# A change to a kernel

A Trainium2 kernel in raw Bass. Each change is traced through the code before it is run; then its result is given, and at the end why.

## The inputs

From the reference program:

~~~python
D_MODEL = 1024
BATCH = 1
SEQ = 256
DEPTH = 2
SSM_GROUP = 16
SSM_GROUPS = 32
SSM_WIDTH = SSM_GROUP * SSM_GROUPS
SSM_STATE = 64
N_HEADS = 8
HEAD_DIM = 64
V_DIM = 2 * HEAD_DIM
QK_WIDTH = N_HEADS * 2 * HEAD_DIM
ATTN_WIDTH = N_HEADS * V_DIM
Q_BLOCK = 128
ROPE_THETA = 10000.0
IN_COLS = SSM_WIDTH + 2 * QK_WIDTH + ATTN_WIDTH + 2 * D_MODEL
SPLITS = [SSM_WIDTH,
          SSM_WIDTH + QK_WIDTH,
          SSM_WIDTH + 2 * QK_WIDTH,
          SSM_WIDTH + 2 * QK_WIDTH + ATTN_WIDTH,
          SSM_WIDTH + 2 * QK_WIDTH + ATTN_WIDTH + D_MODEL]
D_FF = 2816
N_EXPERTS = 8
TOP_K = 2
N_DENSE = (DEPTH + 1) // 2
N_MOE = DEPTH // 2
EPS = 1e-6
SUBLN_EPS = 1e-5
kernel_name = 'hybrid_s5_diffattn_moe_trunk'
~~~

The reference program's inputs, by name, type and shape:

~~~text
x: float32 [1, 256, 1024]
positions: int32 [1, 256]
mix_norm: float32 [2, 1024]
w_in: float32 [2, 1024, 5632]
ssm_lambda_re: float32 [2, 32, 64]
ssm_lambda_im: float32 [2, 32, 64]
ssm_log_dt: float32 [2, 32]
ssm_b_re: float32 [2, 32, 64, 16]
ssm_b_im: float32 [2, 32, 64, 16]
ssm_c_re: float32 [2, 32, 16, 64]
ssm_c_im: float32 [2, 32, 16, 64]
ssm_d: float32 [2, 32, 16]
w_glu: float32 [2, 512, 512]
b_glu: float32 [2, 512]
lambda_q1: float32 [2, 64]
lambda_k1: float32 [2, 64]
lambda_q2: float32 [2, 64]
lambda_k2: float32 [2, 64]
subln: float32 [2, 128]
w_proj_ssm: float32 [2, 512, 1024]
w_proj_attn: float32 [2, 1024, 1024]
w_out: float32 [2, 1024, 1024]
ffn_norm: float32 [2, 1024]
dense_w_gate: float32 [1, 1024, 2816]
dense_w_up: float32 [1, 1024, 2816]
dense_w_down: float32 [1, 2816, 1024]
router_w: float32 [1, 1024, 8]
moe_w_gate: float32 [1, 8, 1024, 2816]
moe_w_up: float32 [1, 8, 1024, 2816]
moe_w_down: float32 [1, 8, 2816, 1024]
final_norm: float32 [1024]
~~~

## The kernel

This version passes the check below. Parts that the changes do not touch are left out, as marked.

~~~python
import math
from contextlib import ExitStack
import numpy as np
import concourse.bass as bass
from concourse import mybir
F32 = mybir.dt.float32
F32R = mybir.dt.float32r
BF16 = mybir.dt.bfloat16
I32 = mybir.dt.int32
U32 = mybir.dt.uint32
ALU = mybir.AluOpType
ACT = mybir.ActivationFunctionType
AX_X = mybir.AxisListType.X
P = 128
SEQ, D, DEPTH = 256, 1024, 2
NT = SEQ // P
# ... lines 17 to 22 left out
HEADS, HD = 8, 64
SCALE = HD ** -0.5
FF, EXPERTS = 2816, 8
# ... lines 26 to 31 left out
MAX_ROUNDS = EXPERTS + 3
# ... lines 33 to 37 left out
SEG = 33
# ... lines 39 to 60 left out
FFN_SLOTS = [("g", 0), ("u", 0)]
# ... lines 62 to 65 left out
NB = 6
ROUND_SLOTS = [(w, 0, h) for w in "gu" for h in range(2)]
# ... lines 68 to 116 left out
for _l in range(DEPTH):
    TR += [(_l, "h1", g) for g in range(4)]
    for _s in range(SEG):
        for _w, _h in mixer_mid(_s) + mixer_tail(_s):
            if _w in ("wT", "o", "oT"):
                TR.append((_l, _w, _h))
            if _w in ("qkT", "mT"):
                TR += [(_l, _w, 2 * _h), (_l, _w, 2 * _h + 1)]
    TR += [(_l, "h2", g) for g in range(4)]
# ... lines 126 to 132 stand in the diff
    ctx = ExitStack()
    with ctx:
        here = [(nc.sbuf_base + 63) // 64 * 64]
        def at(name, shape, dt, addr):
            return nc.alloc_sbuf_tensor_at(name, list(shape), dt, offset=addr)
# ... lines 138 to 150 left out
        def sem(name):
            return ctx.enter_context(nc.semaphore(name))
# ... lines 153 to 191 left out
        oss = sb("o_stat", [P, 2])
        oms = sb("o_mean", [P, 2])
        ors = sb("o_rstd", [P, 2])
        wpow = sb("turn_dve", [P, 8, 4])
        wpowp = sb("turn_pool", [P, 8, 4])
        a_q, a_k, a_v = room(8192), room(8192), room(8192)
# ... lines 198 to 205 left out
        xn = at("x_normed", [P, NT, D], F32, a_v)
# ... lines 207 to 228 left out
        wT = at("attn_wT", [P, 384], F32, a_att + 3072)
        osq = sb("o_square_out", [P, 256])
        osb = at("o_tok", [P, 256], F32, a_att + 4608)
# ... lines 232 to 234 left out
        act_t = at("act_ff", [P, 2 * SEQ], F32, a_q)
        sg = at("silu_g", [P, 2 * SEQ], F32, a_q + 2048)
        aTh = at("actT_hi", [P, 2, 2, SEQ], F32R, a_u)
        aTl = at("actT_lo", [P, 2, 2, SEQ], F32R, a_yh)
        hsh = at("hsT_hi", [P, KD, P], F32R, a_k)
        hsl = at("hsT_lo", [P, KD, P], F32R, a_k + 4096)
        moe_act = at("eact_tok", [P, 512], F32, a_q)
        moe_sg = at("esilu_g", [P, 512], F32, a_q + 2048)
        bTh = at("eactT_hi", [P, 2, 4, P], F32R, a_hT)
        bTl = at("eactT_lo", [P, 2, 4, P], F32R, a_hT + 4096)
# ... lines 245 to 250 stand in the diff
        ST = at("selectT", [P, SEQ], F32R, a_att + 1024)
        gfin = at("final_gain", [P, D], F32, a_u)
        outt = at("out_tok", [P, NT, D], F32, a_k)
        mp = [a_tab]
        def rt(name, shape, dt=F32):
            a = mp[0]
            mp[0] += size(shape, dt)
            return at(name, shape, dt, a)
        rw = rt("router_w", [P, KD, EXPERTS])
        rwh = rt("router_w_hi", [P, KD, EXPERTS], F32R)
        rwl = rt("router_w_lo", [P, KD, EXPERTS], F32R)
        lgT = rt("logits_by_expert", [P, SEQ])
        lg = rt("logits", [P, NT, 8])
        top = rt("top8", [P, NT, 8])
        topi = rt("top8_at", [P, NT, 8], U32)
        topf = rt("top_at_f", [P, NT, 8])
        five = rt("per_expert", [P, 1 + 2 * NT, 8])
# ... lines 268 to 272 left out
        g1 = rt("gate_first", [P, NT])
        g2 = rt("gate_second", [P, NT])
        M = rt("chosen", [P, NT, 8])
        below = rt("below", [P, P])
        ones = rt("ones", [P, P])
        cnt = rt("expert_counts", [P, 8])
        over = rt("over", [P, 8])
        overc = rt("over_cum", [P, 8])
        ohr = rt("over_round", [P, 3, 8])
        prod = rt("over_prod", [P, 3, 1 + 2 * NT, 8])
        picked = rt("over_picked", [P, 3, 1 + 2 * NT])
        placeR = rt("round_place", [P, NT, 12])
        gateR = rt("round_gate", [P, NT, 12])
        eF = rt("round_expert_f", [P, 12])
        eI = rt("round_expert", [P, 12], I32)
        rF = rt("rounds_f", [P, 1])
        rI = rt("rounds", [P, 1], I32)
# ... lines 290 to 295 stand in the diff
            a = sp_[0]
            sp_[0] += size(shape, dt)
            return at(name, shape, dt, a)
# ... lines 299 to 319 left out
        def bank(b):
            return PS[:, b, :]
        s_raw = [sem(f"raw_landed{p}") for p in range(NR)]
        s_hi, s_lo, s_used = sem("w_hi_ready"), sem("w_lo_ready"), sem("w_used")
        s_x0, s_set, s_cols, s_c, s_b = sem("x_landed"), sem("rows_landed"), sem("columns_landed"), sem("c_landed"), sem("b_landed")
        s_gf, s_rw, s_out = sem("final_gain_landed"), sem("router_landed"), sem("out_stored")
        s_pool, s_dve, s_actc = sem("pool_step"), sem("dve_step"), sem("act_step")
        s_const = sem("constants_ready")
        s_ang, s_trig, s_dt = sem("angles_ready"), sem("trig_ready"), sem("dt_ready")
        s_tabp, s_prep = sem("turns_by_pool"), sem("c_scaled")
        s_ss, s_rstd, s_xn = sem("norm_sum"), sem("norm_rstd_ready"), sem("x_normed_ready")
        s_tr, s_thi = sem("tr_written"), sem("tr_hi_taken")
        s_trf = [sem("tr_free_even"), sem("tr_free_odd")]
        s_acc, s_accA, s_accV = sem("acc_written"), sem("acc_taken_act"), sem("acc_taken_dve")
        s_rope = sem("roped")
        s_bu, s_buf, s_scan, s_rot = sem("bu_written"), sem("bu_taken"), sem("scanned"), sem("turned_back")
        s_yc, s_yv = sem("y_products"), sem("y_taken")
# ... lines 337 to 343 stand in the diff
        s_lg, s_route = sem("exp_second_ready"), sem("routed")
        s_M = sem("choices_ready")
# ... lines 346 to 351 stand in the diff
        GU0 = NJ
        USED0, USED_ROUND = 2 * USED_MIX + USED_FFN, SEG - NB
        def used(seg, i, r=None):
# ... lines 355 to 360 left out
            if seg == 1:
                kind, j = FFN_SLOTS[i]
                if kind == "u":
                    return s_gu, j + 1
                return s_used, USED_MIX + sum(1 for k in range(i + 1) if FFN_SLOTS[k][0] != "u")
            if i in LAST_UP:
                return s_gu, r * NB + (GU0 + LAST_UP.index(i) + 1)
# ... lines 368 to 373 left out
        def freed(n, r=None):
            if r is None:
                return s_trf[n % 2], n // 2 + 1
            return s_trf[n % 2], r * (R_TR // 2) + (n // 2 + 1)
# ... lines 378 to 392 left out
        def act_split(act, seg, i, r=None, ahead=False):
# ... lines 394 to 405 left out
            elif seg == 3 or i < NW:
                if seg:
                    act.wait_ge(*used(seg - 1, i - NW + SEG))
            else:
                act.wait_ge(*used(seg, i - NW))
            nc.scalar.activation(split_of(seg, i)[0], raw_of(seg, i), ACT.Copy).then_inc(s_hi, 1)
        def dve_split(dve, seg, i, r=None, ahead=False):
            dve.wait_ge(s_hi, nslot(seg, i + (SEG + 1 if ahead else 1), r))
            h, l_ = split_of(seg, i)
            nc.vector.tensor_tensor(l_, raw_of(seg, i), h.bitcast(F32), ALU.subtract).then_inc(s_lo, 1)
        def split_ahead(split, eng, seg, i):
            if i + AHEAD < SEG:
                split(eng, seg, i + AHEAD)
            elif seg < 2:
                split(eng, seg + 1, i + AHEAD - SEG)
        def parts(seg, i, k):
            return [a.rearrange("p (k n) -> p k n", k=k) for a in split_of(seg, i)]
        def round_split(split, eng, i, r):
            n = i + RAHEAD
            split(eng, 3, n % SEG, r, ahead=n >= SEG)
        class Own:
# ... lines 427 to 430 left out
                self.n += 1
            def settle(self):
                if self.r is None:
# ... lines 434 to 439 stand in the diff
            stream = t["stream"]
            def load(seg, i, src, r=None, ahead=False):
                if seg < 3:
                    before = seg * SEG + before_in(RAW_POS, i)
                    if before >= 0:
                        sp.wait_ge(s_lo, before + 1)
                elif r is PROLOGUE:
                    sp.wait_ge(s_lo, 3 * SEG + before_in(RAW_POS, i) + 1)
                else:
                    sp.wait_ge(s_lo, nslot(3, before_in(ROUND_POS, i) + (SEG + 1 if ahead else 1), r))
                sp.dma_start(raw_of(seg, i), src).then_inc(landed(seg, i, 0)[0], 16)
            sp.dma_start(x[:, :, :], t["x"].rearrange("(t p) d -> p t d", p=P)).then_inc(s_x0, 16)
            def load_s5(l):
                sp.dma_start(Bst[:, :, :, :], t["s5_b"][l]).then_inc(s_b, 16)
                sp.dma_start(Craw[:, :, :, :], t["s5_c"][l]).then_inc(s_c, 16)
            sp.wait_ge(s_cols, 16)
            sp.wait_ge(s_set, 32)
            for seg in range(3):
                for i in range(SEG):
                    load(seg, i, stream[seg * SEG + i])
# ... lines 460 to 463 left out
            def round_src(i, e):
                return stream[bass.ds(e * SEG + (3 * SEG + i), 1), :, :].rearrange("o p n -> (o p) n")
            for i in range(LOADED):
# ... lines 467 to 472 stand in the diff
                e = sp.value_load(eI[0:1, bass.ds(r, 1)], min_val=0, max_val=EXPERTS - 1)
                for i in range(LOADED, SEG):
                    load(3, i, round_src(i, e), r)
                e = sp.value_load(eI[0:1, bass.ds(r + 1, 1)], min_val=0, max_val=EXPERTS - 1)
                for i in range(ahead):
                    load(3, i, round_src(i, e), r, ahead=True)
            with sp.Fori(0, rounds - 1) as r:
# ... lines 480 to 482 left out
            for q in range(NT):
                sp.wait_ge(s_fin, q + 1)
                sp.dma_start(o[:, q, :], outt[:, q, :]).then_inc(s_out, 16)
            sp.wait_ge(s_out, 16 * NT)
# ... lines 487 to 516 left out
        def _(pool):
# ... lines 518 to 521 left out
            own.do(nc.gpsimd.affine_select(out=ident[:, :], in_=ident[:, :], compare_op=ALU.not_equal, fill=1.0,
                                           base=0, pattern=[[-1, P]], channel_multiplier=1))
            own.do(nc.gpsimd.affine_select(out=maskb[:, :], in_=maskb[:, :], compare_op=ALU.is_ge, fill=NEG,
                                           base=0, pattern=[[-1, P]], channel_multiplier=1))
# ... lines 526 to 534 left out
            for l in range(DEPTH):
                pool.wait_ge(s_trig, 3)
                if l == 1:
                    pool.wait_ge(s_xn, 2)
# ... lines 539 to 544 left out
                for s in range(SEG):
# ... lines 546 to 565 left out
                    if 0 <= s - 17 < HEADS:
                        rms_power(HEADS * l + s - 16, oms, oss, ors, 2, 1.0 / P, SUB_EPS, s_osq, s_ors)
                rms_power(2 + 2 * l, mean, stat, rstd, NT, 1.0 / D, EPS, s_ss, s_rstd)
            own.do(nc.gpsimd.memset(below[:, :], 1.0))
            own.do(nc.gpsimd.iota(iotai[:, :], pattern=[[1, P]], base=0, channel_multiplier=0))
            own.settle()
            own.do(nc.gpsimd.memset(ones[:, :], 1.0))
            own.do(nc.gpsimd.tensor_copy(iota128[:, :], iotai[:, :]))
# ... lines 574 to 579 stand in the diff
            own = Own(act, s_actc)
            act.dma_start(cols[:, :], t["columns"]).then_inc(s_cols, 16)
            act.dma_start(rows_[:, :], t["rows"].to_broadcast([P, 4 * DEPTH * HD + HD // 2])).then_inc(s_set, 16)
            act.dma_start(posi[:, :], t["positions"]).then_inc(s_set, 16)
            def norm_sums(row_tile=None):
                for q in range(NT):
                    if row_tile:
                        row_tile(q)
                    i = nc.scalar.activation(outsq[:, q, :], x[:, q, :], ACT.Square, accum_out=stat[:, q:q + 1])
# ... lines 589 to 605 left out
            def norm_hi(l, which):
                for g in range(4):
                    n = TR_AT[l, ("h1", "h2")[which], g]
                    act.wait_ge(s_tr, n + 1)
                    for kk in range(2):
                        k = 2 * g + kk
                        i = nc.scalar.activation(hTh[:, k, :], bank(4 + n % 2)[:, kk * 256:(kk + 1) * 256], ACT.Copy,
                                                 scale=gains[:, which, l, k:k + 1])
                        if kk:
                            i.then_inc(s_thi, 1)
            for l in range(DEPTH):
# ... lines 617 to 619 left out
                for s in range(SEG):
                    if s == 2:
                        for q in range(2):
                            act.wait_ge(s_acc, 2 * B0 + q + 1)
                            nc.scalar.activation(uT[:, 2 * q:2 * q + 2, :],
                                                 bank(q).rearrange("p (c n) -> p c n", c=2), ACT.Copy).then_inc(s_accA, 1)
# ... lines 626 to 632 left out
                    if s in (12, 14):
                        b = 5 + (s - 12) // 2
                        for q in range(NT):
                            act.wait_ge(s_acc, 2 * (B0 + b) + q + 1)
                            nc.scalar.activation(v[:, q, (b - 5) * 512:(b - 4) * 512],
                                                 bank(2 * PAIR_OF[b] + q), ACT.Copy).then_inc(s_accA, 1)
                    if s in (16, 18, 20, 22):
# ... lines 640 to 643 left out
                        for q in range(NT):
                            act.wait_ge(s_acc, 2 * (B0 + b) + q + 1)
                            nc.scalar.activation(dst[:, q, ((b - 7) % 2) * 512:((b - 7) % 2 + 1) * 512],
                                                 bank(q), ACT.Tanh, scale=0.5).then_inc(s_accA, 1)
                    if 0 <= s - 18 < HEADS:
                        h = s - 18
                        n = TR_AT[l, "oT", h]
                        act.wait_ge(s_tr, n + 1)
                        act.wait_ge(s_rot, CHUNKS * l + 5 + h // 4)
# ... lines 653 to 679 stand in the diff
                    if ke is not None:
                        act.wait_ge(s_yg, (CT + 1) * l + ke + 1)
                        nc.scalar.activation(ySh[:, ke, :], uT[:, ke, :], ACT.Copy, scale=0.5).then_inc(s_ygh, 1)
                    if s in (6, 8, 10, 12):
                        b = (s - 4) // 2
                        dst = qT if b < 3 else kT
                        for q in range(NT):
                            n = TR_AT[l, "qkT", 2 * b + q]
                            act.wait_ge(s_tr, n + 1)
# ... lines 689 to 701 stand in the diff
                        if h:
                            act.wait_ge(s_tr, TR_AT[l, "wT", h - 1] + 1)
                        for q in range(NT):
                            n, off = (q + 1) * P, q * P
                            for c in range(2):
                                src = bank(2 + c)[:, (1 - q) * 256:(1 - q) * 256 + n]
                                i = nc.scalar.activation(prob[:, c, off:off + n], src, ACT.Exp, scale=SCALE,
                                                         bias=nb[:, 2 * q + c:2 * q + c + 1],
                                                         accum_out=sm[:, 2 * q + c:2 * q + c + 1])
                        i.then_inc(s_ex, 1)
                    if s == 23:
                        act.wait_ge(s_yg, (CT + 1) * (l + 1))
                        nc.scalar.activation(ySh[:, :, :], uT[:, :, :], ACT.Copy, scale=0.25).then_inc(s_ygh, 1)
                    if s in (28, 30):
                        for g in (s - 28, s - 27):
                            n = TR_AT[l, "mT", g]
                            act.wait_ge(s_tr, n + 1)
                            nc.scalar.activation(hTh[:, 2 * g:2 * g + 2, :],
                                                 bank(4 + n % 2).rearrange("p (k n) -> p k n", k=2), ACT.Copy,
                                                 scale=0.5).then_inc(s_thi, 1)
                norm_sums(lambda q: act.wait_ge(s_accV, ACCV_L * (l + 1) - (NT - 1) + q))
                if l == 1:
                    act.dma_start(rw[:, :, :], t["router_w"].rearrange("(c p) e -> p c e", p=P)).then_inc(s_rw, 16)
                    act.dma_start(gfin[:, :], t["final_norm"].rearrange("(o d) -> o d", o=1).to_broadcast([P, D])).then_inc(s_gf, 16)
                norm_hi(l, 1)
                if l == 0:
                    for j in range(NJ):
# ... lines 729 to 737 left out
                        nc.scalar.activation(aTh[:, j % 2], act_t[:, :].rearrange("p (k n) -> p k n", k=2),
                                             ACT.Copy).then_inc(s_thi, 1)
                    for i in range(SEG - AHEAD, SEG):
                        split_ahead(act_split, act, 1, i)
                    act.wait_ge(s_xn, 3)
                    norm_sums()
            act.wait_ge(s_rw, 16)
            nc.scalar.activation(rwh[:, :, :], rw[:, :, :], ACT.Copy).then_inc(s_rwh, 1)
            for i in range(RAHEAD):
                act_split(act, 3, i, PROLOGUE)
            def hs_hi(b, g):
                for kk in range(4):
                    k = 4 * g + kk
                    i = nc.scalar.activation(hsh[:, k, :], b[:, kk * P:(kk + 1) * P], ACT.Copy,
                                             scale=gains[:, 1, 1, k:k + 1])
# ... lines 753 to 755 left out
            for g in range(2):
                n = TR_AT[1, "hs", g]
                act.wait_ge(s_tr, n + 1)
# ... lines 759 to 761 left out
            with act.Fori(0, rounds) as r:
                def written(name):
                    n = TR0 + ROUND_TR.index(name)
                    act.wait_ge(s_tr, r * R_TR + (n + 1))
                    return bank(4 + n % 2)
                def act_hi(j):
                    b, n = written(f"act{j}"), block_width(j)
                    nc.scalar.activation(bTh[:, j % 2, 0:n // P, :], b[:, 0:n].rearrange("p (k n) -> p k n", n=P),
                                         ACT.Copy).then_inc(s_thi, 1)
                for i in range(SEG):
# ... lines 772 to 781 left out
                    if i in LAST_UP:
                        j = LAST_UP.index(i)
                        n = block_width(j)
                        act.wait_ge(s_gu, r * NB + (GU0 + j + 1))
                        act.wait_ge(s_act, r * NB + (GU0 + j))
                        nc.scalar.activation(moe_sg[:, 0:n], bank(2 + 4 * (j % 2))[:, 0:n], ACT.Silu).then_inc(s_sg, 1)
                act.wait_ge(s_used, r * USED_ROUND + (USED0 + USED_ROUND))
                for c in range(2):
                    nc.scalar.activation(ysh[:, c * 512:(c + 1) * 512], bank(c), ACT.Copy).then_inc(s_ysh, 1)
            act.wait_ge(s_xn, 6)
            norm_sums()
        @block.vector
        def _(dve):
            own = Own(dve, s_dve)
            V = nc.vector
            def norm(n):
# ... lines 798 to 800 left out
                i.then_inc(s_xn, 1)
# ... lines 802 to 889 left out
            def lo_of(dst, src, hi, scale, n, last=True):
                i = V.scalar_tensor_tensor(dst, src, scale, hi.bitcast(F32), ALU.mult, ALU.subtract)
                if last:
                    i.then_inc(s_trf[n % 2], 1)
# ... lines 894 to 902 left out
            def rope(l, b, q):
                blk = BLOCK_COUNT * l + b
                dve.wait_ge(s_acc, 2 * blk + q + 1)
                if b > 1 and q == 0:
                    dve.wait_ge(s_tr, TR_AT[l, "qkT", 2 * (b - 1) + 1] + 1)
# ... lines 908 to 942 left out
            for l in range(DEPTH):
# ... lines 944 to 946 left out
                for s in range(SEG):
                    kt, ke = GELU_FROM.get(s), GELU_TO.get(s)
                    if kt is not None:
                        dve.wait_ge(s_yc, CHUNKS * l + 2 * kt + 2)
# ... lines 951 to 956 stand in the diff
                        own.do(V.reciprocal(rs[:, :], sm[:, :]))
                        own.settle()
# ... lines 959 to 974 left out
                    if 0 <= s - 18 < HEADS:
                        h = s - 18
                        n = TR_AT[l, "oT", h]
                        thi[0] += 1
# ... lines 979 to 984 stand in the diff
                                               ALU.add, ALU.mult).then_inc(s_yg, 1)
                    if 0 <= s - 15 < HEADS:
                        h = s - 15
                        dve.wait_ge(s_sc, HEADS * l + h + 1)
                        own.do(V.tensor_reduce(mx[:, 0:2], PS[:, 2:4, 256:384], AX_X, ALU.max))
# ... lines 990 to 995 stand in the diff
                                               ALU.mult, ALU.subtract).then_inc(s_ygl, 1)
                    if l == 0 and s < 3:
# ... lines 998 to 1059 left out
                if l == 0:
# ... lines 1061 to 1087 left out
                    i.then_inc(s_xn, 1)
                    dve.wait_ge(s_xn, 3)
# ... lines 1090 to 1093 left out
            def select():
                own.settle()
                for q in range(NT):
                    i = V.tensor_scalar(S[:, q, :], iota128[:, :], pcol[:, q:q + 1], None, ALU.is_equal)
                    if q:
                        i.then_inc(s_S, 1)
# ... lines 1100 to 1102 left out
            dve.wait_ge(s_tr, n + 1)
            V.tensor_copy(lgT[0:EXPERTS, :], bank(4 + n % 2)[0:EXPERTS, 0:SEQ]).then_inc(s_trf[n % 2], 1)
            n = TR_AT[1, "logits", 0]
            dve.wait_ge(s_tr, n + 1)
            V.tensor_copy(lg[:, :, :], bank(4 + n % 2)[:, 0:16].rearrange("p (t e) -> p t e", t=NT)).then_inc(s_trf[n % 2], 1)
            dve.wait_ge(*freed(n))
# ... lines 1109 to 1136 left out
            dve.wait_ge(s_tr, n + 1)
            own.do(V.scalar_tensor_tensor(placed[:, :, :].rearrange("p t e -> p (t e)"), bank(4 + n % 2)[:, 0:16], 1.0,
                                          M[:, :, :].rearrange("p t e -> p (t e)"), ALU.add, ALU.mult))
            V.tensor_copy(cnt[:, :], bank(4 + n % 2)[:, 16:24]).then_inc(s_trf[n % 2], 1)
            dve.wait_ge(*freed(n))
# ... lines 1142 to 1177 left out
            V.tensor_copy(rI[:, :], rF[:, :]).then_inc(s_route, 1)
# ... lines 1179 to 1191 left out
            own.do(V.memset(ST[:, :].bitcast(F32), 0.0))
# ... lines 1193 to 1201 left out
            base = own.n
            THI0 = thi[0]
            with dve.Fori(0, rounds) as r:
                own.r = r
# ... lines 1206 to 1212 stand in the diff
                    t, n = hi_taken(f"act{j}"), block_width(j)
                    V.tensor_tensor(bTl[:, j % 2, 0:n // P].rearrange("p k n -> p (k n)"), bank(4 + t % 2)[:, 0:n],
                                    bTh[:, j % 2, 0:n // P].rearrange("p k n -> p (k n)").bitcast(F32),
                                    ALU.subtract).then_inc(s_trf[t % 2], 1)
# ... lines 1217 to 1233 stand in the diff
                        act_lo(4)
                    if i == 30:
                        hs_lo(hi_taken("hs0"), 0)
                    if i == 31:
                        act_lo(5)
                        hs_lo(hi_taken("hs1"), 1)
                    if i in LAST_UP[:5] or i == 28:
                        j = LAST_UP.index(i) if i in LAST_UP else 5
                        n = block_width(j)
                        dve.wait_ge(s_sg, r * NB + (GU0 + j + 1))
                        if j == 5:
                            dve.wait_ge(s_tr, r * R_TR + (TR0 + ROUND_TR.index("act4") + 1))
                        V.tensor_tensor(moe_act[:, 0:n], moe_sg[:, 0:n], bank(3 + 4 * (j % 2))[:, 0:n], ALU.mult).then_inc(s_act, 1)
                for c in range(2):
                    dve.wait_ge(s_ysh, r * 2 + (c + 1))
                    V.tensor_tensor(ysl[:, c * 512:(c + 1) * 512], bank(c), ysh[:, c * 512:(c + 1) * 512].bitcast(F32),
# ... lines 1250 to 1255 stand in the diff
            for q in range(NT):
                V.scalar_tensor_tensor(outt[:, q, :], x[:, q, :], rstd[:, q:q + 1], gfin[:, :], ALU.mult,
                                       ALU.mult).then_inc(s_fin, 1)
        @block.tensor
        def _(pe):
            mm = nc.tensor.matmul
            def mm3(out, lh, ll, rh, rl, start, stop):
                mm(out, lh, rh, start=start, stop=False)
                mm(out, ll, rh, start=False, stop=False)
                return mm(out, lh, rl, start=False, stop=stop)
            def tr_bank(n):
                if n >= 2:
                    pe.wait_ge(*freed(n - 2))
                return bank(4 + n % 2)
            def tr_bank_r(r, name):
                n = TR0 + ROUND_TR.index(name)
                pe.wait_ge(*freed(n - 2, r))
                return bank(4 + n % 2)
            def transposes(dst, srcs):
                for k, s in enumerate(srcs):
                    i = nc.tensor.transpose(dst[:, k * P:(k + 1) * P], s, ident[:, :])
                i.then_inc(s_tr, 1)
# ... lines 1278 to 1281 left out
            def between(l, todo):
                for what, h in todo:
                    if what == "scores":
                        if h == 0:
                            acc_free(l, 5)
                            pe.wait_ge(*freed(TR_AT[l, "qkT", 9]))
                        else:
                            pe.wait_ge(s_ex, HEADS * l + h)
                        for c in range(2):
                            for q in (1, 0):
                                n, off = (q + 1) * P, (1 - q) * 256
                                mm(bank(2 + c)[:, off:off + n], qT[c * 64:(c + 1) * 64, h, q * P:(q + 1) * P],
                                   kT[c * 64:(c + 1) * 64, h, 0:n], start=(q == 1), stop=False)
                                i = mm(bank(2 + c)[:, off + q * P:off + n], identb[:, :], maskb[:, :],
                                       start=False, stop=(q == 0))
                        i.then_inc(s_sc, 1)
                    elif what == "wT":
                        b = tr_bank(TR_AT[l, "wT", h])
                        pe.wait_ge(s_w, HEADS * l + h + 1)
                        transposes(b, [prob[:, 0, k * P:(k + 1) * P] for k in range(3)])
                    elif what == "o":
                        b = tr_bank(TR_AT[l, "o", h])
                        pe.wait_ge(*freed(TR_AT[l, "wT", h]))
                        if h == 0:
                            pe.wait_ge(s_accA, ACCA_L * l + 6)
                        vh = [v[:, q, h * P:(h + 1) * P] for q in range(NT)]
                        mm(b[:, 0:P], wT[:, 0:P], vh[0], start=True, stop=False)
                        mm(b[:, P:2 * P], wT[:, P:2 * P], vh[0], start=False, stop=False)
# ... lines 1310 to 1316 stand in the diff
                            b = tr_bank(TR_AT[l, "qkT", 2 * h + q])
                            pe.wait_ge(s_rope, 8 * l + 2 * (h - 1) + q + 1)
                            src = ropeA if q == 0 else ropeC
                            transposes(b, [src[:, k * P:(k + 1) * P] for k in range(4)])
                    elif what == "bu":
# ... lines 1322 to 1328 left out
                        mm(bank(6)[:, 0:256], Bst[rows, 0, kt, :], uT[rows, kt, :], start=True, stop=False)
                        mm(bank(6)[:, 256:512], Bst[rows, 1, kt, :], uT[rows, kt, :], start=False, stop=True).then_inc(s_bu, 1)
# ... lines 1331 to 1355 left out
            for l in range(DEPTH):
                seg = 2 * l
                pe.wait_ge(s_xn, 1 if l == 0 else 4)
                to_T(l, "h1", xn)
                for s in range(SEG):
# ... lines 1361 to 1363 left out
                    if h == 0:
                        if before:
                            acc_free(l, before[-1], q=0)
                        if blk == PA0:
                            pe.wait_ge(s_ex, HEADS * (l + 1))
                    if blk == U_BLOCK:
                        pe.wait_ge(*freed(TR_AT[l, "h1", 2 * h + 1]))
# ... lines 1371 to 1374 left out
                    if blk == PA0:
                        pe.wait_ge(*freed(TR_AT[l, "oT", 3 + 4 * h]))
                    if blk == WO0:
                        pe.wait_ge(*freed(TR_AT[l, "mT", 1 + 2 * h]))
# ... lines 1379 to 1416 left out
                pe.wait_ge(s_xn, 2 + 3 * l)
                to_T(l, "h2", xn)
                if l:
                    pe.wait_ge(*freed(TR_AT[l, "h2", 3]))
                if l == 0:
                    def gate_up2(j):
                        for n, what in enumerate("gu"):
# ... lines 1424 to 1428 left out
                            for c in range(2):
                                cs = slice(c * P, (c + 1) * P)
                                for k in range(KD):
                                    if (j, n, c, k % 2) == (0, 0, 0, 0):
                                        pe.wait_ge(*freed(TR_AT[0, "h2", k // 2]))
# ... lines 1434 to 1457 left out
            i.then_inc(s_tr, 1)
            b = tr_bank(TR_AT[1, "logits", 0])
            pe.wait_ge(*freed(TR_AT[1, "logitsT", 0]))
# ... lines 1461 to 1463 left out
            i.then_inc(s_tr, 1)
# ... lines 1465 to 1470 left out
            mm(b[:, 16:24], ones[:, :], M[:, 1, :], start=False, stop=True).then_inc(s_tr, 1)
            def gather(b, g):
                for kk in range(4):
                    k = 4 * g + kk
                    for q in range(NT):
                        i = mm(b[:, kk * P:(kk + 1) * P], xn[:, q, k * P:(k + 1) * P], S[:, q, :],
                               start=(kk == 0 and q == 0), stop=(kk == 3 and q == 1))
                i.then_inc(s_tr, 1)
            pe.wait_ge(s_S, 1)
            for g in range(2):
                gather(tr_bank(TR_AT[1, "hs", g]), g)
            pe.wait_ge(*freed(TR_AT[1, "hs", 1]))
            pe.wait_ge(s_route, 1)
            rounds = pe.value_load(rI[0:1, 0:1], min_val=EXPERTS, max_val=MAX_ROUNDS)
            def scatter(r):
                pe.wait_ge(s_ysl, r * 2 + 2)
                for q, c, b in SCATTERS:
                    tk, cs = slice(q * P, (q + 1) * P), slice(c * 512, (c + 1) * 512)
                    mm(bank(b), ST[:, tk], ysh[:, cs], start=True, stop=False)
                    mm(bank(b), ST[:, tk], ysl[:, cs], start=False, stop=True).then_inc(s_scat, 1)
            with pe.Fori(0, rounds) as r:
                def up(i):
                    kind, j, h = ROUND_SLOTS[i]
                    n = block_width(j)
                    if kind == "g" and h == 0:
                        if j == 0:
                            pe.wait_ge(*freed(TR0 - 2, r))
                        elif j == 1:
                            pe.wait_ge(s_scatv, r * 4 + 2)
                        else:
                            pe.wait_ge(s_act, r * NB + (GU0 + j - 1))
                    if (kind, j, h) == ("g", 0, 1):
                        pe.wait_ge(*freed(TR0 - 1, r))
# ... lines 1504 to 1510 left out
                def turn(j):
                    b = tr_bank_r(r, f"act{j}")
                    pe.wait_ge(s_act, r * NB + (GU0 + j + 1))
                    transposes(b, [moe_act[:, k * P:(k + 1) * P] for k in range(block_width(j) // P)])
                def down(i):
# ... lines 1516 to 1520 left out
                    pe.wait_ge(*freed(TR0 + ROUND_TR.index(f"act{j}"), r))
# ... lines 1522 to 1527 left out
                                    stop=(d == NJ - 1 and k == 1))
                    m.then_inc(s_used, 1)
# ... lines 1530 to 1547 stand in the diff
                        up(i)
            scatter(rounds)
def by_chunk(a, n):
# ... lines 1551 to 1569 left out
def ffn_slot(gate, up, down, what):
    kind, j = what
# ... lines 1572 to 1574 left out
def round_slot(gate, up, down, what):
    kind, j, h = what
# ... lines 1577 to 1616 left out
~~~

## The check

Each version is built for the chip and then run in the instruction-level simulator with its race detector on. The run must end, and the outputs must be finite and agree with the reference within bounds. A version can fail by a data race, a semaphore race, a deadlock, NaN or inf, wrong values, a read of memory that it has not written, or a refusal by the build. The simulator fills memory that was never written with NaN and refuses most reads of bytes that still belong to an earlier tile. The race detector takes semaphore waits and drains, with what follows from them, as order. Queue order serves between TensorE's matmuls and transposes, except in the row-tile case below; on another engine it does not order a compute instruction's write after an earlier compute instruction's read, whatever the distance. It also counts as data races, when nothing orders them, two engines on one PSUM bank and 32-partition quadrant, reads included; two matmuls from different row tiles of one tiling mode into one bank and quadrant; and two Pool instructions in which different Q7 cores both read or both write the same 16 partitions, the cores being counted from each operand's start partition. A wait on an engine's compute instruction covers its earlier compute instructions. Most reads of SBUF or PSUM bytes last written under another tensor's name are refused, padding included.

## Change 1, to the kernel above

~~~diff
--- before.py
+++ after.py
@@ -126,7 +126,7 @@
     TR += [] if _l == 0 else [(1, "logitsT", 0), (1, "logits", 0), (1, "places", 0),
                                                                     (1, "hs", 0), (1, "hs", 1)]
 TR_AT = {what: n for n, what in enumerate(TR)}
-ROUND_TR = ["ST0", "ST1"] + [f"act{j}" for j in range(NB - 1)] + ["hs0", f"act{NB - 1}", "hs1"]
+ROUND_TR = ["ST", "idx"] + [f"act{j}" for j in range(NB - 1)] + ["hs0", f"act{NB - 1}", "hs1"]
 def block_width(j):
     return 512 if j < NB - 1 else FF - 512 * (NB - 1)
 def trunk(nc, t):
@@ -245,6 +245,7 @@
         rawx = at("w_raw_more", [P, 1, SLOT], F32, a_tab + 8192)
         whx = [at("w_hi_more0", [P, 1, SLOT], F32R, a_rr), at("w_hi_more1", [P, 1, SLOT], F32R, a_tab + 16384)]
         wlx = [at("w_lo_more0", [P, 1, SLOT], F32R, a_rr + 8192), at("w_lo_more1", [P, 1, SLOT], F32R, a_tab + 24576)]
+        xg = at("x_gathered", [P, D], F32, a_q + 4096)
         ysh = at("y_slots_hi", [P, D], F32R, a_yh)
         ysl = at("y_slots_lo", [P, D], F32R, a_yl)
         S = at("select", [P, NT, P], F32, a_att)
@@ -290,6 +291,8 @@
         iota128 = rt("iota128", [P, P])
         iotai = rt("iota_int", [P, P], I32)
         pcol = rt("place_now", [P, NT])
+        tok = rt("token_number", [P, NT])
+        idx = rt("slot_token", [P, 1], U32)
         gcol = rt("gate_now", [P, NT])
         sp_ = [a_k]
         def su(name, shape, dt=F32):
@@ -337,7 +340,7 @@
         s_gsq, s_gin, s_gth, s_yg, s_ygh, s_ygl = (sem("gelu_square"), sem("gelu_inner"), sem("gelu_tanh_ready"),
                                                    sem("gelu_ready"), sem("yS_hi_ready"), sem("yS_lo_ready"))
         s_sc, s_nb, s_ex, s_w = sem("scores_written"), sem("exp_bias_ready"), sem("exp_ready"), sem("attn_w_ready")
-        s_osq, s_ors = sem("o_squared"), sem("o_rstd_ready")
+        s_osq, s_ors, s_on = sem("o_squared"), sem("o_rstd_ready"), sem("o_normed")
         s_m = sem("m_ready")
         s_alo = sem("actT_lo_ready")
         s_gu, s_sg, s_act = sem("gate_up_written"), sem("silu_ready"), sem("act_ready")
@@ -346,6 +349,7 @@
         s_rwh, s_rwl = sem("router_w_hi_ready"), sem("router_w_lo_ready")
         s_S, s_ysh, s_ysl, s_scat, s_scatv = sem("select_ready"), sem("y_hi_ready"), sem("y_lo_ready"), sem("scattered"), sem("scatter_taken")
         s_fin = sem("out_ready")
+        s_tok, s_xd, s_xg = sem("token_numbers_ready"), sem("x_rows_stored"), sem("x_gathered_landed")
         R_TR = len(ROUND_TR)
         TR0 = len(TR)
         USED_MIX, USED_FFN = 15, 2 * NJ
@@ -434,6 +438,7 @@
                     self.eng.wait_ge(self.s, self.n)
                 else:
                     self.eng.wait_ge(self.s, self.r * self.per + self.n)
+        rows_d = nc.dram_tensor("x_normed_rows", (SEQ, D), F32, kind="Internal").ap()
         block = ctx.enter_context(nc.Block())
         @block.sync
         def _(sp):
@@ -467,6 +472,8 @@
                 if i == NRAW:
                     sp.wait_ge(s_m, 4)
                 load(3, i, stream[3 * SEG + i], PROLOGUE)
+            sp.wait_ge(s_xn, 5)
+            sp.dma_start(rows_d.rearrange("(t p) d -> p t d", p=P), xn[:, :, :]).then_inc(s_xd, 16)
             sp.wait_ge(s_route, 1)
             rounds = sp.value_load(rI[0:1, 0:1], min_val=EXPERTS, max_val=MAX_ROUNDS)
             def load_round(r, ahead):
@@ -574,6 +581,17 @@
             own.do(nc.gpsimd.tensor_copy(iota8[:, :], iotai[:, 0:8]))
             nc.gpsimd.affine_select(out=below[:, :], in_=below[:, :], compare_op=ALU.is_gt, fill=0.0,
                                     base=0, pattern=[[1, P]], channel_multiplier=-1).then_inc(s_const, 1)
+            own.settle()
+            for q in range(NT):
+                nc.gpsimd.iota(iotai[:, q:q + 1], pattern=[[1, 1]], base=q * P, channel_multiplier=1).then_inc(s_tok, 1)
+            pool.wait_ge(s_tok, NT)
+            nc.gpsimd.tensor_copy(tok[:, :], iotai[:, 0:NT]).then_inc(s_tok, 1)
+            pool.wait_ge(s_xd, 16)
+            for r in range(MAX_ROUNDS):
+                n = TR0 + r * R_TR + ROUND_TR.index("idx")
+                pool.wait_ge(*freed(n))
+                nc.gpsimd.indirect_dma_start(xg[:, :], None, rows_d[:, :], bass.IndirectOffsetOnAxis(ap=idx[:, 0:1], axis=0)).then_inc(s_xg, 16)
+            pool.wait_ge(s_xg, 16 * MAX_ROUNDS)
             rms_power(5, mean, stat, rstd, NT, 1.0 / D, EPS, s_ss, s_rstd)
         @block.scalar
         def _(act):
@@ -653,27 +671,16 @@
                         nc.scalar.activation(yBh[:, h, :], bank(4 + n % 2)[:, 0:256], ACT.Copy,
                                              scale=subg[:, l:l + 1]).then_inc(s_thi, 1)
                     if 0 <= s - 17 < HEADS:
-                        n = TR_AT[l, "o", s - 17]
-                        act.wait_ge(s_tr, n + 1)
+                        act.wait_ge(*freed(TR_AT[l, "o", s - 17]))
                         for q in range(NT):
-                            i = nc.scalar.activation(osq[:, q * P:(q + 1) * P], bank(4 + n % 2)[:, q * P:(q + 1) * P],
-                                                     ACT.Square, accum_out=oss[:, q:q + 1])
+                            i = nc.scalar.activation(osq[:, q * P:(q + 1) * P], osb[:, q * P:(q + 1) * P], ACT.Square,
+                                                     accum_out=oss[:, q:q + 1])
                         i.then_inc(s_osq, 1)
                     kt, ke = GELU_FROM.get(s), GELU_TO.get(s)
                     if kt is not None:
                         act.wait_ge(s_yv, CT * l + kt + 1)
                         nc.scalar.activation(gel[:, kt, :], uT[:, kt, :], ACT.Square).then_inc(s_gsq, 1)
                     split_ahead(act_split, act, seg, s)
-                    if 0 <= s - 17 < HEADS:
-                        h = s - 17
-                        n = TR_AT[l, "o", h]
-                        act.wait_ge(s_ors, HEADS * l + h + 1)
-                        if h:
-                            act.wait_ge(s_tr, TR_AT[l, "oT", h - 1] + 1)
-                        for q in range(NT):
-                            i = nc.scalar.activation(osb[:, q * P:(q + 1) * P], bank(4 + n % 2)[:, q * P:(q + 1) * P],
-                                                     ACT.Copy, scale=ors[:, q:q + 1])
-                        i.then_inc(s_trf[n % 2], 1)
                     if kt is not None:
                         act.wait_ge(s_gin, CT * l + kt + 1)
                         nc.scalar.activation(gth[:, kt, :], gel[:, kt, :], ACT.Tanh, scale=math.sqrt(2 / math.pi)).then_inc(s_gth, 1)
@@ -689,13 +696,6 @@
                             h0 = ((b - 1) % 2) * 4
                             nc.scalar.activation(dst[:, h0:h0 + 4, q * P:(q + 1) * P],
                                                  bank(4 + n % 2).rearrange("p (h n) -> p h n", h=4), ACT.Copy).then_inc(s_trf[n % 2], 1)
-                    if 0 <= s - 16 < HEADS:
-                        h = s - 16
-                        n = TR_AT[l, "wT", h]
-                        act.wait_ge(s_tr, n + 1)
-                        if h:
-                            act.wait_ge(s_tr, TR_AT[l, "o", h - 1] + 1)
-                        nc.scalar.activation(wT[:, :], bank(4 + n % 2)[:, 0:384], ACT.Copy).then_inc(s_trf[n % 2], 1)
                     if 0 <= s - 15 < HEADS:
                         h = s - 15
                         act.wait_ge(s_nb, HEADS * l + h + 1)
@@ -951,6 +951,13 @@
                         V.scalar_tensor_tensor(uT[:, kt, :], uT[:, kt, :], dskip[:, l, kt:kt + 1],
                                                bank(7)[:, (kt % 2) * 256:(kt % 2 + 1) * 256],
                                                ALU.mult, ALU.add).then_inc(s_yv, 1)
+                    if 0 <= s - 17 < HEADS:
+                        h = s - 17
+                        n = TR_AT[l, "o", h]
+                        dve.wait_ge(s_tr, n + 1)
+                        if h:
+                            dve.wait_ge(s_tr, TR_AT[l, "oT", h - 1] + 1)
+                        V.tensor_copy(osb[:, :], bank(4 + n % 2)[:, 0:256]).then_inc(s_trf[n % 2], 1)
                     if 0 <= s - 16 < HEADS:
                         h = s - 16
                         dve.wait_ge(s_ex, HEADS * l + h + 1)
@@ -979,6 +986,13 @@
                         dve.wait_ge(s_thi, thi[0])
                         dve.wait_ge(s_rot, CHUNKS * l + 7 + h // 4)
                         lo_of(yBl[:, h, :], bank(4 + n % 2)[:, 0:256], yBh[:, h, :], subg[:, l:l + 1], n)
+                    if 0 <= s - 16 < HEADS:
+                        h = s - 16
+                        n = TR_AT[l, "wT", h]
+                        dve.wait_ge(s_tr, n + 1)
+                        if h:
+                            dve.wait_ge(s_tr, TR_AT[l, "o", h - 1] + 1)
+                        V.tensor_copy(wT[:, :], bank(4 + n % 2)[:, 0:384]).then_inc(s_trf[n % 2], 1)
                     if ke is not None:
                         dve.wait_ge(s_gth, CT * l + ke + 1)
                         V.scalar_tensor_tensor(uT[:, ke, :], gth[:, ke, :], 1.0, uT[:, ke, :],
@@ -990,6 +1004,13 @@
                         own.do(V.tensor_reduce(mx[:, 2:4], PS[:, 2:4, 0:256], AX_X, ALU.max))
                         own.settle()
                         V.tensor_scalar(nb[:, :], mx[:, :], -SCALE, None, ALU.mult).then_inc(s_nb, 1)
+                    if 0 <= s - 17 < HEADS:
+                        h = s - 17
+                        dve.wait_ge(s_ors, HEADS * l + h + 1)
+                        for q in range(NT):
+                            i = V.tensor_scalar(osb[:, q * P:(q + 1) * P], osb[:, q * P:(q + 1) * P], ors[:, q:q + 1],
+                                                None, ALU.mult)
+                        i.then_inc(s_on, 1)
                     if ke is not None:
                         dve.wait_ge(s_ygh, (CT + 1) * l + ke + 1)
                         V.scalar_tensor_tensor(ySl[:, ke, :], uT[:, ke, :], 0.5, ySh[:, ke, :].bitcast(F32),
@@ -1206,7 +1227,7 @@
                 his = [0]
                 def hi_taken(name):
                     his[0] += 1
-                    assert [w for w in ROUND_TR if w[:2] != "ST"][his[0] - 1] == name
+                    assert [w for w in ROUND_TR if w not in ("ST", "idx")][his[0] - 1] == name
                     dve.wait_ge(s_thi, r * (2 + NB) + (THI0 + his[0]))
                     return TR0 + ROUND_TR.index(name)
                 def act_lo(j):
@@ -1217,17 +1238,20 @@
                 for i in range(SEG):
                     if i == 3:
                         scattered(r)
-                        for q in range(NT):
-                            n = TR0 + ROUND_TR.index(f"ST{q}")
-                            dve.wait_ge(s_tr, r * R_TR + (n + 1))
-                            V.tensor_copy(ST[:, q * P:(q + 1) * P], bank(4 + n % 2)[:, 0:P]).then_inc(s_trf[n % 2], 1)
+                        n = TR0 + ROUND_TR.index("ST")
+                        dve.wait_ge(s_tr, r * R_TR + (n + 1))
+                        V.tensor_copy(ST[:, :], bank(4 + n % 2)[:, 0:SEQ]).then_inc(s_trf[n % 2], 1)
                     round_split(dve_split, dve, i, r)
                     if i == 4:
                         dve.wait_ge(s_scatv, r * 4 + 4)
                         own.do(V.tensor_copy(gcol[:, :], gateR[:, :, bass.ds(r, 1)].rearrange("p t o -> p (t o)")))
+                    if i == 6:
+                        n = TR0 + ROUND_TR.index("idx")
+                        dve.wait_ge(s_tr, r * R_TR + (n + 1))
+                        V.tensor_copy(idx[:, :], bank(4 + n % 2)[:, 0:1]).then_inc(s_trf[n % 2], 1)
                     if i in (7, 13, 19, 25):
                         act_lo((i - 7) // 6)
-                    if i == SEG // 2:
+                    if i == 4:
                         own.do(V.tensor_copy(pcol[:, :], placeR[:, :, bass.ds(r + 1, 1)].rearrange("p t o -> p (t o)")))
                         select()
                     if i == 29:
@@ -1250,6 +1274,8 @@
                                     ALU.subtract).then_inc(s_ysl, 1)
             assert own.n - base == own.per
             scattered(rounds)
+            n = TR0 + ROUND_TR.index("idx")
+            V.tensor_copy(pcol[:, 1:2], rF[:, :]).then_inc(s_trf[n % 2], (MAX_ROUNDS - EXPERTS) * (R_TR // 2))
             V.tensor_copy(pcol[:, 0:1], rF[:, :]).then_inc(s_xn, 1)
             dve.wait_ge(s_gf, 16)
             dve.wait_ge(s_rstd, 5)
@@ -1310,7 +1336,7 @@
                         mm(b[:, P:2 * P], wT[:, 2 * P:3 * P], vh[1], start=False, stop=True).then_inc(s_tr, 1)
                     elif what == "oT":
                         b = tr_bank(TR_AT[l, "oT", h])
-                        pe.wait_ge(*freed(TR_AT[l, "o", h]))
+                        pe.wait_ge(s_on, HEADS * l + h + 1)
                         transposes(b, [osb[:, q * P:(q + 1) * P] for q in range(NT)])
                     elif what == "qkT":
                         for q in range(NT):
@@ -1530,18 +1556,24 @@
                 for i in range(SEG):
                     if i == 3:
                         scatter(r)
+                        transposes(tr_bank_r(r, "ST"), [S[:, q, :] for q in range(NT)])
+                    if i == 6:
+                        b = tr_bank_r(r, "idx")
+                        pe.wait_ge(s_S, r + 2)
+                        pe.wait_ge(s_tok, NT + 1)
                         for q in range(NT):
-                            transposes(tr_bank_r(r, f"ST{q}"), [S[:, q, :]])
+                            m = mm(b[:, 0:1], S[:, q, :], tok[:, q:q + 1], start=(q == 0), stop=(q == NT - 1))
+                        m.then_inc(s_tr, 1)
                     if i in (7, 13, 19, 25):
                         turn((i - 7) // 6)
                     if i == 29:
                         turn(4)
                     if i == 30:
-                        pe.wait_ge(s_S, r + 2)
-                        gather(tr_bank_r(r, "hs0"), 0)
+                        pe.wait_ge(s_xg, r * 16 + 16)
+                        transposes(tr_bank_r(r, "hs0"), [xg[:, k * P:(k + 1) * P] for k in range(4)])
                     if i == 31:
                         turn(5)
-                        gather(tr_bank_r(r, "hs1"), 1)
+                        transposes(tr_bank_r(r, "hs1"), [xg[:, k * P:(k + 1) * P] for k in range(4, 8)])
                     if ROUND_SLOTS[i][0] == "d":
                         down(i)
                     else:
~~~

### Trace

1. Hunks in order.
   - `ROUND_TR`: "ST0","ST1" become "ST","idx"; length stays 10.
   - `xg` [P,1024] F32 at `a_q + 4096`; `tok`, `idx` in `rt`.
   - Semaphores `s_on`, `s_tok`, `s_xd`, `s_xg`; DRAM tensor `rows_d`.
   - SP stores `xn` to `rows_d`.
   - Pool builds `tok`, then issues `MAX_ROUNDS` = 11 indirect gathers into `xg`.
   - ACT squares `osb`; its `osb` scaling and `wT` copy go.
   - DVE copies o to `osb`, copies `wT`, scales `osb` in place.
   - DVE rounds: one ST copy, an `idx` copy, `select()` at i == 4.
   - DVE end: an increment of (11-8)*5 = 15 on a `s_trf`.
   - PE: oT waits `s_on`; ST in one bank; an idx matmul; hs0/hs1 become transposes of `xg`.

2. Space. `xg` takes 4096 bytes, a_q+4096 to a_q+8192, inside `room(8192)`. `act_ff`/`moe_act` and `silu_g`/`moe_sg` end at a_q+4096, so no overlap shows. `tok` and `idx` add 12 bytes before padding; the printed `rt` items sum to roughly 5.4 KiB before `rawx` at a_tab+8192, with a few small lines left out. No problem follows.

3. Token numbers. `own.settle()` closes the earlier reads of `iotai`. Two iotas raise `s_tok` to 2, Pool waits 2, and the copy raises it to 3. PE waits `NT + 1` = 3. Values are q*128+p, matching the "(t p) d" layout of `rows_d`. Closed by `pe.wait_ge(s_tok, NT + 1)`.

4. `rows_d`. SP waits `s_xn` 5, the value PE also uses for layer 1's h2 (2+3*1). Pool waits `s_xd` 16, a full DMA count, before the first gather. Does this delay SP into a cycle? SP goes on to `s_route`, whose visible producers need no gather. No cycle appears.

5. Attention, o path at s. DVE waits o(s-17) and oT(s-18), then copies to `osb` and frees the bank. ACT waits that free, squares, and raises `s_osq`; Pool raises `s_ors`; DVE waits it and scales, raising `s_on`; PE transposes oT in the tail of the same trip. Can DVE overwrite `osb` early? For h = 1 it waits for oT 0 in `s_tr` and had waited `s_ors` 1, which follows ACT's read. The in-place scale is ordered after the copy by the same chain. `oss` and `ors` are reused only after DVE's later copy, which follows its own earlier wait or scale. Closed for h = 0, 1 and 7 alike.

6. Does the move of `wT` and o to DVE deadlock? With PE order o(s-17), oT(s-18), wT(s-16), o's bank predecessor is oT(s-19), released by `lo_of` in the previous trip. wT's predecessor o(s-17) is released by DVE's copy to `osb` before DVE waits for wT. PE's wT waits `s_w`, produced after the o copy. The order itself is in left-out `mixer_mid` and `mixer_tail`; on this order the chain runs. The removed ACT waits on oT(h-1) and o(h-1) reappear on DVE.

7. Round indices. R_TR = 10, so each parity advances by 5 per round. ST is TR0 and idx is TR0+1, in the places of ST0 and ST1; act0..hs1 keep their numbers. The ST copy waits `scattered(r)`, so PE's reads of the old `ST` are finished. Order holds.

8. `select()` at i == 4 writes `S` for r+1. PE's ST transposes of the round-r `S` precede the `s_tr` value DVE waits at i == 3. The idx matmul waits `s_S` r+2: 2 at r = 0, 6 at r = 4, 9 at r = 7. Its [128,1] output uses `S` and `tok`, both F32, so sums up to 255 are token numbers. The U32 copy reads PSUM on DVE, which is legal. `own.do` still occurs three times per round, so the `own.per` assertion is undisturbed. An empty slot gives index 0 and a finite row, and its zero column in `S` scatters nothing.

9. Live gathers. At r = 0 Pool waits idx freed, gather 0 runs, and PE waits `s_xg` 16 before hs0. At r = 4 the wait is 80, at r = 7 it is 128. Gather r+1 waits DVE's idx copy of r+1, which waits PE's idx matmul of r+1, after PE's hs0/hs1 of r. So the write of `xg`, its read and the next write are ordered by waits. The overwrite of `idx` is ordered by the same chain.

10. Gathers past `rounds`. Pool's loop is static: r = 0..10. `rounds` lies between 8 and 11. With rounds = 8, the waits for r = 8, 9, 10 need TR0/2+41, +46, +51 if TR0 is even. After eight rounds the parity stands at TR0/2+40; DVE's final +15 takes it to TR0/2+55. All three waits pass, so no hang. That increment follows `scattered(rounds)`, so PE is done with `xg`.

11. Are these gathers ordered with each other? The increment of 15 opens all three waits at once. Gather 8 writes `xg[:, :]`, then gathers 9 and 10 write the same 4096 bytes in every partition. Between them Pool has only `pool.wait_ge(*freed(n))`, already satisfied; the sole `s_xg` wait on Pool is after the loop. PE waits no `s_xg` value beyond 128. The Trainium skill's page on DMA says two DMAs through the same engine and queue are not ordered, since an earlier write may be unfinished when a later one completes, and that the completion semaphore is the ordering. So three writes of `xg` are in flight unordered. That they carry the same data does not order them.

12. Does the run have unused rounds? One spare gather is harmless, since the last live one is ordered; two or three collide, so rounds of 8 or 9 show it. 256 tokens with two choices make 512 places over 8 experts, 64 on average against 128 per round. An extra round needs an expert above 128, so 8 or 9 is likely, though the routing data are not printed.

13. Other places. `pcol[:, 1:2]` at the end follows `scattered(rounds)`, which follows the last `select`. Transposes of `xg` give [d, slot], the layout the old gather gave. Pool's final `rms_power(5)` comes after the gathers, and the DVE `s_xn` signal does not wait on Pool, so nothing cycles. The Trainium skill's overview gives compute increments as 1; whether the builder refuses 15 is not shown.

14. Weighing. The live path closes everywhere tested. The unused-round gathers write one buffer with no completion wait between them, met whenever at most 9 rounds run. The forecast is a data race on `xg`; the doubts are whether the detector treats one Pool queue's DMAs as ordered, and the actual round count.

Verdict before the run: it fails with a data race (chance of passing: 36 in 100).

### Result

The version failed with a data race.

~~~text
RaceCondition: Single-core race (core 0)
WRITE(square_out_85) without proper synchronization with prior op WRITE(x_gathered_130) that updates x_gathered_landed to 144, but this WRITE only waited on x_gathered_landed >= 128. The prior op is SDMA packets on SWDGE queue 0 (qPoolDynamic) engines 0,1,2,3,4,5,6,7,8,9,10,11,12,13,14,15 (#8 on engine 0).
Prior Instruction I-1715 :  PL DMACopy out=[dt.float32@x_gathered_130_set:[[1024, 128], [1, 1024]]] in=[dt.float32@x_normed_rows_set:[[1024, 256], [1, 1024]], dt.uint32@slot_token_171_set:[[1, 128], [1, 1]], R[Pool_last_index_1713]] queue=qPoolDynamic mode=Copy oob_is_err=True cce_op=AluOpType.bypass single_packet=False ant_dge_precooked=False  update:S[x_gathered_landed]+=16
Current Instruction I-2838 : ACT Activation out=[dt.float32@square_out_85_set+1024:[[2048, 128], [1, 1024]], dt.float32@norm_stat_69_set+1:[[4, 128], [1, 1]]] in=[dt.float32@x_tok_49_set+1024:[[2048, 128], [1, 1024]], 0, 1, 0] func=ActivationFunctionType.Square  update:S[norm_sum]++1
~~~

## Trying a fix

ACT's last `norm_sums()` writes the second row of `square_out`, 1024 fp32 elements in. The message pairs it with the gather into `x_gathered` that raises `s_xg` to 144, the ninth (r = 8). The tensors therefore overlap, and `outsq` likely starts at `a_q`. ACT's known count, 128, covers only eight gathers. With eight rounds, DVE's added `+15` releases gathers 8 to 10, then DVE raises `s_xn` to 6; ACT waits only for that. The static gather loop and `xg` at `a_q + 4096` set this off. ACT must wait for all eleven gathers, 176, at this reuse. Step 11 names a sibling: the spare gathers write `xg` with no completion wait between them. Pool's wait belongs inside the loop.

~~~diff
--- before.py
+++ after.py
@@ -592,5 +592,5 @@
                 pool.wait_ge(*freed(n))
                 nc.gpsimd.indirect_dma_start(xg[:, :], None, rows_d[:, :], bass.IndirectOffsetOnAxis(ap=idx[:, 0:1], axis=0)).then_inc(s_xg, 16)
-            pool.wait_ge(s_xg, 16 * MAX_ROUNDS)
+                pool.wait_ge(s_xg, 16 * (r + 1))
             rms_power(5, mean, stat, rstd, NT, 1.0 / D, EPS, s_ss, s_rstd)
         @block.scalar
@@ -790,4 +790,5 @@
                     nc.scalar.activation(ysh[:, c * 512:(c + 1) * 512], bank(c), ACT.Copy).then_inc(s_ysh, 1)
             act.wait_ge(s_xn, 6)
+            act.wait_ge(s_xg, 16 * MAX_ROUNDS)
             norm_sums()
         @block.vector
~~~

Each gather now starts after the previous one has landed, and ACT reuses the bytes only after count 176. No cycle follows: the spare gathers need DVE's `+15`, which does not depend on the final norm, and Pool's `rms_power(5)` still follows the loop. No space is added. The remaining risk is a fault hidden until now: the values, the increment of 15, or another tensor sharing those bytes at the end. The live path looks closed, so passing is likelier. Chance of passing: 83 in 100.

The patched version passed the check.

The pass confirms the two waits together: `act.wait_ge(s_xg, 16 * MAX_ROUNDS)` puts the last squares after all eleven gathers, and Pool's wait puts each gather after the one before. That cures both pairs, though the patched version was not run on a chip. The final norm gives up its overlap with spare gathers. No run tested Pool's in-loop wait alone; live rounds were already ordered through PE.

## Why change 1 failed

Rule, from the message: a DMA's write counts as finished for an instruction that has waited, itself or through another engine's waits, for its full increment; here ACT knew only 128 of the 144, and nothing else ordered its last squares after the ninth gather. Each live gather has such a waiter in PE; a spare one has none but Pool, whose wait ACT's last norm does not follow. Before the change there were no gathers, and the version passed with `act.wait_ge(s_xn, 6)` as the printed wait before the last squares.

On a chip probably only the checker objects: on the printed lines nothing reads `outsq`, the sums leave by `accum_out`, and `xg` has no reader after the last round.

The trace in hindsight. The outcome was right through a different pair: step 11 took gather against gather, the message names a spare gather against ACT's `outsq` write. Steps 10 and 11 found the root, spare gathers that nothing but Pool's final wait covers.

Step 12 is false in "One spare gather is harmless": the message's prior op is the first spare. Step 14's "met whenever at most 9 rounds run" holds for its own pair; the reported pair needs only one spare, which ten rounds also leave.

Step 2's "so no overlap shows" looked only at printed neighbours, and its "No problem follows" is false: `outsq`, whose declaration is left out, overlaps `xg`.

Settled: eight rounds ran, so there were three spares. Whether the detector also reports gather against gather was not run, since the patched version has a wait for that pair too.

To carry over. When a statically unrolled DMA loop runs past the consumer's dynamic trip count, check the surplus transfers against every later read or write of the destination's address range, aliases under other names included, as well as against each other.
